# A change to a kernel

A Trainium2 kernel in raw Bass. Each change is traced through the code before it is run; then its result is given, and at the end why.

## The inputs

From the reference program:

~~~python
D_MODEL = 1024
BATCH = 1
SEQ = 256
DEPTH = 2
HEAD_DIM = 64
N_MIXERS = 4
GROUP_HEADS = D_MODEL // HEAD_DIM // N_MIXERS
GROUP_WIDTH = GROUP_HEADS * HEAD_DIM
MIX_WIDTH = N_MIXERS * GROUP_WIDTH
MLA_Q_RANK = 256
MLA_KV_RANK = 128
MLA_NOPE = 64
MLA_ROPE = 32
MLA_V = HEAD_DIM
DIL_CONFIGS = ((128, 1), (512, 4), (2048, 16))
DIFF_QK = HEAD_DIM // 2
DIFF_V = HEAD_DIM
D_FF_DENSE = 2816
N_EXPERTS = 8
TOP_K = 2
D_FF_EXPERT = 3584
N_DENSE = (DEPTH + 1) // 2
N_MOE = DEPTH // 2
ROPE_THETA = 10000.0
NORM_EPS = 1e-6
BLOCK = 128
NEG_INF = -1e30
IN_SIZES = (MLA_Q_RANK, MLA_KV_RANK, MLA_ROPE,
            GROUP_WIDTH, GROUP_WIDTH, GROUP_WIDTH,
            GROUP_WIDTH, GROUP_WIDTH, GROUP_WIDTH, GROUP_HEADS,
            GROUP_WIDTH, GROUP_WIDTH, GROUP_WIDTH)
IN_WIDTH = 2724
kernel_name = 'hybrid_parallel_group_decoder'
_drawn_inputs = setup_inputs
def setup_inputs(seed: int = 0) -> dict:
    key = jax.random.key(seed)
    ks = jax.random.split(key, 24)
    gain = lambda k, shape: 1.0 + _normal(k, shape, 0.01)
    return {
        'x': _normal(ks[0], (BATCH, SEQ, D_MODEL), 1.0),
        'g_mix': gain(ks[1], (DEPTH, D_MODEL)),
        'w_in': _normal(ks[2], (DEPTH, D_MODEL, IN_WIDTH), D_MODEL ** -0.5),
        'b_forget': _normal(ks[3], (DEPTH, GROUP_HEADS), 0.1),
        'g_q_lat': gain(ks[4], (DEPTH, MLA_Q_RANK)),
        'g_kv_lat': gain(ks[5], (DEPTH, MLA_KV_RANK)),
        'w_uq': _normal(ks[6], (DEPTH, MLA_Q_RANK, GROUP_HEADS * (MLA_NOPE + MLA_ROPE)), MLA_Q_RANK ** -0.5),
        'w_ukv': _normal(ks[7], (DEPTH, MLA_KV_RANK, GROUP_HEADS * (MLA_NOPE + MLA_V)), MLA_KV_RANK ** -0.5),
        'lambda_q1': _normal(ks[8], (DEPTH, DIFF_QK), 0.1),
        'lambda_k1': _normal(ks[9], (DEPTH, DIFF_QK), 0.1),
        'lambda_q2': _normal(ks[10], (DEPTH, DIFF_QK), 0.1),
        'lambda_k2': _normal(ks[11], (DEPTH, DIFF_QK), 0.1),
        'g_diff_sub': gain(ks[12], (DEPTH, DIFF_V)),
        'w_out': _normal(ks[13], (DEPTH, MIX_WIDTH, D_MODEL), MIX_WIDTH ** -0.5),
        'g_ffn': gain(ks[14], (DEPTH, D_MODEL)),
        'w_ffn_gate': _normal(ks[15], (N_DENSE, D_MODEL, D_FF_DENSE), D_MODEL ** -0.5),
        'w_ffn_up': _normal(ks[16], (N_DENSE, D_MODEL, D_FF_DENSE), D_MODEL ** -0.5),
        'w_ffn_down': _normal(ks[17], (N_DENSE, D_FF_DENSE, D_MODEL), D_FF_DENSE ** -0.5),
        'w_router': _normal(ks[18], (N_MOE, D_MODEL, N_EXPERTS), D_MODEL ** -0.5),
        'w_exp_gate': _normal(ks[19], (N_MOE, N_EXPERTS, D_MODEL, D_FF_EXPERT), D_MODEL ** -0.5),
        'w_exp_up': _normal(ks[20], (N_MOE, N_EXPERTS, D_MODEL, D_FF_EXPERT), D_MODEL ** -0.5),
        'w_exp_down': _normal(ks[21], (N_MOE, N_EXPERTS, D_FF_EXPERT, D_MODEL), D_FF_EXPERT ** -0.5),
        'g_final': gain(ks[22], (D_MODEL,)),
    }
def setup_inputs(seed=0):
    import zlib
    import numpy as np
    out = dict(_drawn_inputs(seed))
    spreads = {}
    factors = {'g_mix': 3.965,
     'g_q_lat': 8.0,
     'g_kv_lat': 8.0,
     'g_diff_sub': 16.034,
     'g_final': 31.929,
     'g_ffn': 5.279}
    for name, (base, spread) in spreads.items():
        noise = np.random.default_rng([zlib.crc32(name.encode()), seed]).standard_normal(out[name].shape)
        drawn = base * np.exp(spread * noise) if base else spread * noise
        out[name] = jnp.asarray(drawn.astype(out[name].dtype))
    for name, factor in factors.items():
        out[name] = (out[name] * factor).astype(out[name].dtype)
    return out
~~~

## The kernel

This version passes the check below. Parts that the changes do not touch are left out, as marked.

~~~python
import math
from contextlib import ExitStack
import concourse.bass as bass
import numpy as np
from concourse import mybir
F32 = mybir.dt.float32
F32R = mybir.dt.float32r
I32 = mybir.dt.int32
U32 = mybir.dt.uint32
ALU = mybir.AluOpType
ACT = mybir.ActivationFunctionType
AX = mybir.AxisListType
P = 128
D_MODEL, SEQ, DEPTH = 1024, 256, 2
TILES = SEQ // P
KC = D_MODEL // P
HEADS, HEAD_DIM = 4, 64
# ... lines 18 to 22 left out
D_FF, D_FF_EXPERT, EXPERTS = 2816, 3584, 8
# ... lines 24 to 32 left out
NZ = len(Z_COLS)
RING = 7
SLOT = 4096
FW = 512
FF_STEPS = -(-D_FF // FW)
EX_STEPS = D_FF_EXPERT // FW
# ... lines 39 to 43 left out
JOBS = (("D", 0, 8, 0, 128), ("D", 1, 4, 0, 256), ("D", 1, 4, 4, 256), ("A", 0, 4, 0, 128),
# ... lines 45 to 48 left out
YCOL = {"A": 0, "B": GROUP, "C": 2 * GROUP, "D": 3 * GROUP}
D_JOBS = 3
PE_ORDER = """
Z.0.0 Z.0.1 Z.1 Z.2.0 Z.2.1 Z.3 Z.4.0 Z.4.1 Z.5 Z.6 Z.7 LT.0 LT.1 Z.8.0 Z.8.1 Z.9 LM.0 LM.1 Z.10 Z.11
QD.0 QD.1 Z.12.0 Z.12.1 Z.13 S.0 Z.14 S.1 Z.15 S.2 Z.16.0 T.0.0 Z.16.1 Z.17 T.1.0 V.0 QA.0 QA.1 Z.18 QA.2 QA.3 Z.19
S.3 T.2.0 V.1 Z.20.0 Z.20.1 Z.21 T.3.0 S.4 V.2 QB.0 QB.1 Z.22 CS Z.23 T.4.0 S.5 V.3 T.4.1 QC.0 QC.1 S.6 QC.2 T.5.0 QC.3
V.4 S.7 Y0.0 Y0.1 T.6.0 V.5 W.24 T.6.1 W.25 S.8 T.7.0 V.6 W.26 W.27 YB T.8.0 V.7 T.8.1 W.28.0 YC.0 W.29.0 V.8
W.30.0 W.31.0 YC.1 W.28.1 W.30.1 NT.0 W.29.1 NT.1 NT.2
# ... lines 57 to 66 stand in the diff
""".split()
DVE_END = ("X.0 X.1 N.0 NTe.0 X.2 hTl.0 NTe.1 NTe.2 X.3 hTl.1 hTl.2 NTe.3 hTl.3 N.1 N.2 N.3".split(),
           "X.0 X.1 N.0 NTe.0 X.2 NTe.1 NTe.2 HN.0.0 HN.0.1 RT.0 X.3 PL.0 NTe.3 RT.1 HN.1.0 PL.1 HN.1.1 N.1 XL.0 XL.1 N.2 N.3".split())
# ... lines 70 to 76 stand in the diff
""".split()
ACT_END = ("N.0 hTh.0 hTh.1 hTh.2 hTh.3 N.1 SQ.0 SQ.1 N.2 N.3".split(),
           "N.0 SQ.0 N.1 SQ.1 N.2 N.3 XH.0 XH.1".split())
W_UNITS = [(0, (6, 7)), (0, (0, 1)), (1, (6, 7)), (1, (0, 1)), (0, (2, 3)), (1, (2, 3)), (0, (4, 5)), (1, (4, 5))]
MIX_UNITS = 4 * NZ + len(W_UNITS)
def step_of(text):
    name, *at = text.split(".")
    return name, [int(n) for n in at]
# ... lines 85 to 93 left out
def spot(k, s):
    g, _, n, _, _ = JOBS[k]
# ... lines 96 to 98 left out
def head_blocks(k):
    g, _, n, _, nk = JOBS[k]
    heads = range(n) if g != "D" else range(0, n, 2)
    nh = len(heads)
    all_ = [(spot(k, s), kb, kb * nh + i) for kb in range(nk // P) for i, s in enumerate(heads)]
# ... lines 104 to 107 left out
def _constants():
# ... lines 109 to 111 left out
    parts = [
# ... lines 113 to 123 left out
    for half in (16, 32):
        inv = np.float32(10000.0) ** (-np.arange(half, dtype=np.float32) / np.float32(half))
        for t in range(TILES):
            ang = (np.arange(P, dtype=np.float32)[:, None] + P * t) * inv[None, :].astype(np.float32)
            parts += [(f"cos{half}_{t}", np.cos(ang)), (f"sin{half}_{t}", np.sin(ang)),
                      (f"nsin{half}_{t}", -np.sin(ang))]
    at = 0
    for name, a in parts:
        CONST[name] = (at, a.shape[1])
        at += a.shape[1]
    return np.ascontiguousarray(np.concatenate([a for _, a in parts], axis=1).astype(np.float32))
CONSTANTS = _constants()
ALL = slice(None)
def plan_chunks(w):
    chunks = []
    def rows(src):
        return src.rearrange("(c p) f -> p c f", p=P)
    for l in range(DEPTH):
        for c in range(NZ):
            a, b = Z_COLS[c]
            if c == 2:
                chunks.append([(0, (2, HEADS * QK_A), ALL, rows(w["w_uq"][l])),
                               (2 * HEADS * QK_A, (1, 2 * GROUP), ALL, rows(w["w_ukv"][l]))])
            if c == 2:
                chunks.append([(0, (KC, b - a + HEADS), slice(0, b - a), rows(w["w_in"][l][:, a:b])),
                               (0, (KC, b - a + HEADS), slice(b - a, None),
                                rows(w["w_in"][l][:, FCOL:FCOL + HEADS]))])
            else:
                chunks.append([(0, (KC, b - a), ALL, rows(w["w_in"][l][:, a:b]))])
        for h in range(2):
            chunks.append([(0, (KC, FW), ALL, rows(w["w_out"][l][:, h * FW:(h + 1) * FW]))])
        if l == 0:
            for kind, s in ff_order(FF_STEPS):
                a, b = s * FW, min((s + 1) * FW, D_FF)
                if kind == "d":
                    chunks.append([(0, ((b - a) // P, D_MODEL), ALL, rows(w["w_ffn_down"][0][a:b, :]))])
                else:
# ... lines 161 to 172 stand in the diff
    out = []
    for s in range(steps):
        out += [("g", s), ("u", s)]
        if s:
            out.append(("d", s - 1))
    return out + [("d", steps - 1)]
UNITS = 4
# ... lines 180 to 185 left out
L_CHUNKS = NZ + 1 + 2
FF_AT = L_CHUNKS
L1_AT = L_CHUNKS + 3 * FF_STEPS
EX_AT = L1_AT + L_CHUNKS
# ... lines 190 to 192 left out
EX_POS = {c: i for i, c in enumerate(ff_order(EX_STEPS))}
FF_POS = {c: FF_AT + i for i, c in enumerate(ff_order(FF_STEPS))}
# ... lines 195 to 203 left out
FF_UNIT = {c: FF_BASE + sum(ff_quarters(s) for _, s in ff_order(FF_STEPS)[:i]) for i, c in enumerate(ff_order(FF_STEPS))}
# ... lines 205 to 213 left out
def chunk_slot(n):
    return SLOT_OF[n] if n < EX_AT else EX_SLOTS[(n - EX_AT) % RING]
def units_through(n):
    if FF_AT <= n < L1_AT:
        kind, s = ff_order(FF_STEPS)[n - FF_AT]
# ... lines 219 to 222 left out
    return mixer_unit(l, 4 * NZ + max(j for j, u in enumerate(W_UNITS) if u[0] == int(name[1])) + 1)
def build(nc, w, out):
    chunks = plan_chunks(w)
    assert len(chunks) == EX_AT
    landed, fill = [], [0] * RING
    for n, loads in enumerate(chunks):
# ... lines 229 to 234 left out
    for c in range(EX_CHUNKS):
        fill[chunk_slot(EX_AT + c)] += 16
        landed_ex.append(fill[chunk_slot(EX_AT + c)])
    EX_LAND = 16 * EX_CHUNKS // RING
    with ExitStack() as ctx:
        def sb(name, shape, dt=F32):
            return ctx.enter_context(nc.sbuf_tensor(name, shape, dt))
        def sem(name):
            return ctx.enter_context(nc.semaphore(name))
        ps = ctx.enter_context(nc.psum_tensor("ps", [P, 8, 512], F32))
        mixer_mem = ExitStack()
        def mx(name, shape, dt=F32):
            return mixer_mem.enter_context(nc.sbuf_tensor(name, shape, dt))
        ring_a = sb("ring_a", [P, RING_A, SLOT])
        split = sb("split", [P, UNITS, 2, 1024], F32R)
# ... lines 250 to 255 left out
        const = sb("const", [P, CONSTANTS.shape[1]])
# ... lines 257 to 267 left out
        rstd = sb("rstd", [P, 6, TILES])
# ... lines 269 to 283 left out
        route = sb("route", [P, 4, TILES])
# ... lines 285 to 296 left out
        E = mx("E", [P, 2, 1024])
        pT = mx("pT", [P, 2, 8, P])
        qA = z[:, :, 0:HEADS * QK_A]
        latn = E[:, :, :].rearrange("p a b -> p (a b)")[:, 0:TILES * 384].rearrange("p (t n) -> p t n", t=TILES)
# ... lines 301 to 331 left out
        z0_in = [sem(f"z0_in{u}") for u in range(4)]
# ... lines 333 to 345 left out
        def per_layer(name):
            return [sem(f"{name}_{l}") for l in range(DEPTH)]
# ... lines 348 to 390 left out
        logit_ps, top_done, route_exp, chosen_done = sem("logit_ps"), sem("top_done"), sem("route_exp"), sem("chosen_done")
# ... lines 392 to 420 left out
        def bc(ap, axis, shape):
            return ap.unsqueeze(axis).to_broadcast(shape)
# ... lines 423 to 425 left out
        def mixer_part(l, j):
# ... lines 427 to 433 left out
            return n, ks, wid, slot_view(n, 0, (KC, wid))[:, ks[0]:ks[0] + 2, :]
        def slot_view(n, first, shape):
            a, b = shape
            return slot_buf(n)[:, first:first + a * b].rearrange("p (a b) -> p a b", a=a)
        def score_places(k):
            g, _, n, _, _ = JOBS[k]
            banks = ps[:, 2 if g == "D" else 4:6, :]
            return banks.rearrange("p a b -> p (a b)").rearrange("p (s n) -> p s n", s=n)
        def ex_unit(u, cols=1024):
            return split[:, u % UNITS, 0, 0:cols], split[:, u % UNITS, 1, 0:cols]
        def as_block(ap, n):
            return ap.rearrange("p (a b) -> p a b", a=n)
        def ff_parts(kind, s):
            n, nq = FF_POS[(kind, s)], ff_quarters(s)
            if kind == "d":
                w_c = slot_view(n, 0, (nq, D_MODEL))
                return [(FF_UNIT[(kind, s)] + q, w_c[:, q:q + 1, :]) for q in range(nq)]
            w_c = slot_view(n, 0, (KC, nq * P))
            return [(FF_UNIT[(kind, s)] + q, w_c[:, :, q * P:(q + 1) * P]) for q in range(nq)]
        def ex_part(c, u):
            return slot_buf(EX_AT + c)[:, u * 1024:(u + 1) * 1024]
# ... lines 455 to 464 left out
        def _(sp):
            def slot_free(n):
                k = chunk_slot(n)
                before = [m for m in range(min(n, EX_AT)) if chunk_slot(m) == k]
                l = 0 if n < L1_AT else 1
                if k >= RING_A and not any(m >= (FF_AT if l == 0 else EX_AT) for m in before):
                    sp.wait_ge(y_done[l], NJ)
                if before:
                    m = before[-1]
                    if m in (mixer_chunk(0, "LM"), mixer_chunk(1, "LM")):
                        sp.wait_ge(lm_ps[0 if m < FF_AT else 1], 2 * TILES)
                    else:
                        sp.wait_ge(lo_done, units_through(m))
            def load(n):
                slot_free(n)
                for first, shape, cols, src in chunks[n]:
                    sp.dma_start(slot_view(n, first, shape)[:, :, cols], src).then_inc(slot_in[chunk_slot(n)], 16)
            def load_x(t):
                sp.dma_start(x[:, t, :], w["x"][0].rearrange("(t p) d -> p t d", p=P)[:, t, :]).then_inc(x_in[t], 16)
            load_x(0)
            head = CONST["ident"][1]
            first = [(const[:, 0:head], w["const"][:, 0:head])]
            for name in ("g_mix", "g_ffn"):
                a = GAIN_AT[name]
                first.append((g_rows[a:a + DEPTH * KC, :], w[name].rearrange("l (c p) -> (l c) p", p=P)))
            for l in range(DEPTH):
                a = GAIN_AT["latent"] + 3 * l
                first += [(g_rows[a:a + 2, :], w["g_q_lat"][l].rearrange("(c p) -> c p", p=P)),
                          (g_rows[a + 2:a + 3, :], w["g_kv_lat"][l].rearrange("(c p) -> c p", p=P))]
# ... lines 494 to 506 stand in the diff
            for i, name in enumerate(("lambda_q1", "lambda_k1", "lambda_q2", "lambda_k2")):
                small.append((lam_in[:, i, :, :].rearrange("p l n -> p (l n)"),
                              w[name].rearrange("l n -> (l n)").partition_broadcast(P)))
# ... lines 510 to 516 stand in the diff
            down_w = w["w_exp_down"].rearrange("l e (q p) d -> p (l e q) d", p=P)
            FQ = D_FF_EXPERT // P
            def expert_chunk(i, e, c):
                n = EX_AT + c
                if c < RING:
                    slot_free(n)
                sp.wait_ge(lo_done, i * EX_UNITS + (EX_BASE + 4 * (c - RING + 1)))
                kind, s = ff_order(EX_STEPS)[c % EX_CHUNKS]
                if kind == "d":
                    dst = slot_view(n, 0, (4, D_MODEL))
                    src = down_w[:, bass.ds(e * FQ + 4 * s, 4), :]
                else:
                    dst = slot_view(n, 0, (KC, FW))
                    src = (gate_w if kind == "g" else up_w)[:, bass.ds(e * KC, KC), s * FW:(s + 1) * FW]
                sp.dma_start(dst, src).then_inc(slot_in[chunk_slot(n)], 16)
            def expert_items(first):
                with sp.Fori(first, first + EXPERTS - 1) as i:
                    for c in range(1, EX_CHUNKS):
                        expert_chunk(i, i - first, c)
                    expert_chunk(i, i - first + 1, EX_CHUNKS)
                last = first + EXPERTS - 1
                for c in range(1, EX_CHUNKS):
                    expert_chunk(last, EXPERTS - 1, c)
            def store(r):
                for t in range(TILES):
                    sp.wait_ge(out_ready, r * TILES + t + 1)
                    sp.dma_start(out[0].rearrange("(t p) d -> p t d", p=P)[:, t, :], hn[:, t, :]).then_inc(stored, 16)
            expert_chunk(0, 0, 0)
            expert_items(0)
            sp.wait_ge(count_done, 1)
            count = sp.value_load(most_i[0:1, 0:1], min_val=0, max_val=SEQ)
            store(0)
            sp.wait_ge(stored, 16 * TILES)
            for r in range(1, ROUNDS):
                with sp.If(count > r * SLOTS):
                    expert_chunk(r * EXPERTS - 1, 0, EX_CHUNKS)
                    expert_items(r * EXPERTS)
                    store(r)
                    sp.wait_ge(stored, 16 * TILES * (r + 1))
        @block.gpsimd
        def _(pool):
# ... lines 558 to 562 left out
            def rsqrt_mean(dst, src, n, width, signal):
                link(pool.tensor_scalar(dst, src, 1.0 / n, EPS, ALU.mult, ALU.add))
                pool.tensor_tensor(dst, dst, half_neg[:, 0:width], ALU.pow).then_inc(signal, 1)
            def norm(n):
                for t in range(TILES):
                    pool.wait_ge(sq_done, TILES * n + t + 1)
                    rsqrt_mean(rstd[:, n, t:t + 1], sumsq[:, n, t:t + 1], D_MODEL, 1, rstd_done)
            def rope_b_tile(l, t):
                shape = [P, 2 * HEADS, HEAD_DIM // 2]
# ... lines 572 to 574 left out
                for i in range(2):
                    pool.tensor_tensor(a[:, :, i, :], v[:, :, i, :], bc(cst(f"cos32_{t}"), 1, shape), ALU.mult)
                pool.tensor_tensor(b[:, :, 0, :], v[:, :, 1, :], bc(cst(f"nsin32_{t}"), 1, shape), ALU.mult)
                link(pool.tensor_tensor(b[:, :, 1, :], v[:, :, 0, :], bc(cst(f"sin32_{t}"), 1, shape), ALU.mult))
# ... lines 579 to 670 left out
        def _(act):
# ... lines 672 to 686 left out
            def mixer_high(l, j):
                v = mixer_unit(l, j)
                n, _, wid, src = mixer_part(l, j)
                if n == 0:
                    act.wait_ge(z0_in[j], 16)
# ... lines 692 to 696 left out
            def mixer(l):
                def z_chunk(c, t):
# ... lines 699 to 705 left out
                    rms = rstd[:, 2 * l, t:t + 1]
                    if c == 2:
                        act.activation(z[:, t, FCOL:FCOL + HEADS], ps[:, t, b - a:b - a + HEADS], ACT.Copy, scale=rms)
                    if c == NZ - 1:
                        act.activation(kC[:, t, :, 0:HEAD_DIM], as_block(ps[:, t, 0:GROUP], HEADS), ACT.Copy,
                                       scale=rms).then_inc(aug_done[l], 1)
                        a += GROUP
                    first = Z_COLS[c][0]
                    act.activation(z[:, t, a:b], ps[:, t, a - first:b - first], ACT.Copy,
                                   scale=rms).then_inc(z_done[l], 1)
                def exps(k):
                    act.wait_ge(max_done[l], k + 1)
                    _, _, n, _, nk = JOBS[k]
                    for s in range(n):
                        e = E[:, k % 2, s * nk:(s + 1) * nk]
                        ins = act.activation(e, e, ACT.Exp, bias=neg_max[:, k, s:s + 1],
# ... lines 722 to 728 left out
                def y_high(n):
# ... lines 730 to 738 left out
                    elif step == "Y0":
                        act.activation(yTs[:, 0, 6:8, tok], src[:, 0:2], ACT.Copy, scale=g_sub[:, l:l + 1])
# ... lines 741 to 743 left out
                def latent_products(step, t):
                    if step == "LMq":
# ... lines 746 to 753 left out
                for text in ACT_START[l] + ACT_ORDER:
                    step, at = step_of(text)
                    if step == "H":
# ... lines 757 to 765 left out
                    elif step == "E":
                        z_chunk(at[0], at[1])
                    elif step == "LAM" and l == 0:
                        act.wait_ge(lam_sum, 1)
                        act.activation(lam_s[:, :, :], lam_s[:, :, :], ACT.Exp).then_inc(lam_exp, 1)
                    elif step in ("LMq", "LMk"):
                        latent_products(step, at[0])
                    elif step == "FX":
                        act.wait_ge(f_in[l], 1)
                        link(act.activation(fg[:, 3], fg[:, 2], ACT.Exp))
# ... lines 776 to 782 left out
                for text in ACT_END[l]:
# ... lines 784 to 792 left out
                    elif step == "N":
                        expert_chunk(0, 0, at[0], at[0] + 1)
            def dense_chunk(kind, s, first=0, last=4):
# ... lines 796 to 798 left out
                for v, src in ff_parts(kind, s)[first:last]:
                    if v >= UNITS:
                        act.wait_ge(unit_done, v + 1 - UNITS)
                    dst = ex_unit(v, src.shape[1] * src.shape[2])[0]
                    act.activation(as_block(dst, src.shape[1]), src, ACT.Copy).then_inc(hi_done, 1)
            def expert_chunk(i, c, first=0, last=4):
                if first == 0:
                    act.wait_ge(slot_in[chunk_slot(EX_AT + c)],
                                i * EX_LAND + (landed_ex[c % EX_CHUNKS] + (c // EX_CHUNKS) * EX_LAND))
                for u in range(first, last):
                    v = EX_BASE + 4 * c + u
                    act.wait_ge(unit_done, i * EX_UNITS + (v + 1 - UNITS))
                    act.activation(ex_unit(v)[0], ex_part(c, u), ACT.Copy).then_inc(hi_done, 1)
            def high(n, b, src):
                t, half = tile_half(n, b)
                act.activation(hTs[:, 0, 4 * half:4 * half + 4, t * P:(t + 1) * P], src, ACT.Copy).then_inc(hTh_done, 1)
            def high_hT(n, b):
                t, half = tile_half(n, b)
# ... lines 817 to 823 stand in the diff
                    for what, j in after.get(n, ()):
                        nq = ff_quarters(j)
                        if what == "silu":
                            act.wait_ge(ff_gd, j + 1)
                            act.activation(ff_act[:, 0:nq * SEQ], ff_act[:, 0:nq * SEQ], ACT.Silu).then_inc(ff_sd, 1)
                        elif what == "parts":
                            act.wait_ge(ff_ad, j + 1)
                            if j:
                                act.wait_ge(unit_done, FF_UNIT[("d", j - 1)] + ff_quarters(j - 1))
                            act.activation(acts[:, 0, 0:nq * SEQ], ff_act[:, 0:nq * SEQ], ACT.Copy).then_inc(ff_ah, 1)
            def silu(n):
# ... lines 835 to 842 left out
                               ACT.Copy).then_inc(acth_done, 1)
            def first_high(half):
                if half:
                    act.wait_ge(xg_ps, 1)
                else:
                    act.wait_ge(first_ps, 1)
                at = slice(4 * half, 4 * half + 4)
                act.activation(xgTs[0][:, 0, at], xg_bank()[:, at], ACT.Copy).then_inc(xgh_done if half else first_h, 1)
# ... lines 851 to 856 stand in the diff
                    act.wait_ge(meta_in, 16 * ROUNDS)
                    if i == LAST_ITEM + 1:
                        act.wait_ge(stored, 16 * TILES)
                    elif scatters_before(i):
                        act.wait_ge(scattered, 16 * scatters_before(i))
                act.activation(ex_out[:, xcols(h)], ps[:, 2 + h, :], ACT.Copy, scale=gate_of(i)).then_inc(eo_done, 1)
            def expert_items(first):
                after = tasks(EX_STEPS)
                last = first + EXPERTS - 1
                for i in range(first, last + 1):
                    for c in range(1, EX_CHUNKS):
                        if c == 1 and i > first:
# ... lines 869 to 874 stand in the diff
                            expert_chunk(i, c, 1, 4)
                        else:
                            expert_chunk(i, c)
                        for what, j in after.get(c, ()):
                            if what == "silu":
                                silu(i * EX_STEPS + j)
                            elif what == "parts" and j < EX_STEPS - 1:
                                act_high(i * EX_STEPS + j)
                        if c == TURN_AT + 1 and i < last:
                            token_high(i + 1)
                    if i < last:
                        expert_chunk(i, EX_CHUNKS)
                    put_out(i, 0)
                if last != LAST_ITEM:
                    put_out(last, 1)
            def final_squares(n):
                for t in range(TILES):
                    if n == 2 * DEPTH:
                        act.wait_ge(x_done, 2 * (n - 1) + t + 1)
                    else:
# ... lines 895 to 907 stand in the diff
            count = act.value_load(most_i[0:1, 0:1], min_val=0, max_val=SEQ)
            for r in range(1, ROUNDS):
                with act.If(count > r * SLOTS):
                    expert_chunk(r * EXPERTS, 0)
                    token_high(r * EXPERTS)
                    expert_items(r * EXPERTS)
                    final_squares(2 * DEPTH + r)
        @block.vector
        def _(dve):
# ... lines 917 to 921 left out
            def turned(n, b):
# ... lines 923 to 928 left out
            def token_rows(t, h):
                dve.wait_ge(grow_in, 16)
                dve.wait_ge(rstd_done, TILES * 3 + t + 1)
                dve.scalar_tensor_tensor(hn[:, t, xcols(h)], x[:, t, xcols(h)], rstd[:, 3, t:t + 1], g_row[:, xcols(h)],
                                         ALU.mult, ALU.mult).then_inc(hn_done, 1)
            def mixer_low(l, j):
                v = mixer_unit(l, j)
                _, _, wid, src = mixer_part(l, j)
# ... lines 937 to 939 left out
            def rope(v, n, half, t):
                a = tmp_a[:, 0:n * 2 * half].rearrange("p (h i d) -> p h i d", h=n, i=2)
                b = tmp_b[:, 0:n * 2 * half].rearrange("p (h i d) -> p h i d", h=n, i=2)
                for i in range(2):
                    dve.tensor_tensor(a[:, :, i, :], v[:, :, i, :],
                                      bc(cst(f"cos{half}_{t}"), 1, [P, n, half]), ALU.mult)
                dve.tensor_tensor(b[:, :, 0, :], v[:, :, 1, :],
                                  bc(cst(f"nsin{half}_{t}"), 1, [P, n, half]), ALU.mult)
                link(dve.tensor_tensor(b[:, :, 1, :], v[:, :, 0, :],
                                       bc(cst(f"sin{half}_{t}"), 1, [P, n, half]), ALU.mult))
                return dve.tensor_tensor(v, a, b, ALU.add)
            def mixer(l):
# ... lines 952 to 954 left out
                def latents():
                    dve.wait_ge(z_done[l], 2)
                    for t in range(TILES):
                        for i, (a, n) in enumerate(((CQ, Q_RANK), (CKV, KV_RANK))):
# ... lines 959 to 991 left out
                def mask(k):
                    g, t, n, _, nk = JOBS[k]
                    dve.wait_ge(s_ps[l], k + 1)
                    m = cst("dilated" if g == "B" else "causal")[:, SEQ - nk:]
                    e = E[:, k % 2, 0:n * nk].rearrange("p (s n) -> p s n", s=n)
# ... lines 997 to 1001 left out
                def combine(k):
                    _, _, n, _, nk = JOBS[k]
# ... lines 1004 to 1009 left out
                    e = E[:, k % 2, 0:n * nk].rearrange("p (m i r n) -> p m i r n", m=2, i=2, n=nk)
# ... lines 1011 to 1018 left out
                def output(k):
                    g, t, n, s0, _ = JOBS[k]
# ... lines 1021 to 1023 left out
                    dst = y[:, t, c0:c0 + nh * HEAD_DIM]
                    dve.wait_ge(pv_ps[l], k + 1)
                    if g == "D":
                        r = row_inv[:, k, 0:n].rearrange("p (m i r) -> p m i r", m=2, i=2)[:, :, 0, :]
                        ins = dve.tensor_tensor(dst.rearrange("p (r m d) -> p r m d", m=2, d=HEAD_DIM),
                                                o.rearrange("p (r m d) -> p r m d", m=2, d=HEAD_DIM),
                                                bc(r.rearrange("p m r -> p r m"), 3, [P, n // 4, 2, HEAD_DIM]), ALU.mult)
                    elif g == "B":
                        ins = dve.tensor_tensor(dst.rearrange("p (b a d) -> p a b d", a=2, b=2),
# ... lines 1033 to 1035 left out
                    else:
                        ins = dve.tensor_tensor(dst.rearrange("p (h d) -> p h d", h=nh),
# ... lines 1038 to 1092 left out
                    ins.then_inc(x_done if h else x_half[l], 1)
                yd = y[:, :, 3 * GROUP:].rearrange("p t (h d) -> p t h d", h=HEADS)
                ropes = [0]
                for text in DVE_START[l] + DVE_ORDER:
                    step, at = step_of(text)
                    if step == "L":
                        mixer_low(l, at[0])
                    elif step == "turned":
# ... lines 1101 to 1107 stand in the diff
                        dve.tensor_copy(empty_i[:, :], cst("empty")).then_inc(empty_done, 1)
                    elif step == "LAT":
                        latents()
                    elif step == "LAMB" and l == 0:
                        lambdas()
                    elif step == "LTe":
                        latents_turned(at[0])
                    elif step == "RD":
                        rope_d(at[0])
                    elif step == "RA":
                        rope_a(at[0])
                    elif step in ("QDe", "QBe"):
# ... lines 1120 to 1122 left out
                    elif step == "FG":
# ... lines 1124 to 1145 left out
                for text in DVE_END[l]:
# ... lines 1147 to 1149 left out
                    elif step == "NTe":
                        turned(2 * l + 1, at[0])
                    elif step == "hTl":
# ... lines 1153 to 1163 left out
                    elif step == "N":
                        expert_chunk(0, 0, at[0], at[0] + 1)
            def low(dst, src, high, signal):
                dve.tensor_tensor(dst, src, high.bitcast(F32), ALU.subtract).then_inc(signal, 1)
            def dense_chunk(kind, s, first=0, last=4):
                for v, src in ff_parts(kind, s)[first:last]:
                    n = src.shape[1]
                    high, lo = ex_unit(v, n * src.shape[2])
                    dve.wait_ge(hi_done, v + 1)
                    low(as_block(lo, n), src, as_block(high, n), lo_done)
            def expert_chunk(i, c, first=0, last=4):
                for u in range(first, last):
                    v = EX_BASE + 4 * c + u
                    high, lo = ex_unit(v)
                    dve.wait_ge(hi_done, i * EX_UNITS + (v + 1))
                    low(lo, ex_part(c, u), high, lo_done)
            def low_hT(n, b):
                t, half = tile_half(n, b)
                dve.wait_ge(hTh_done, 4 * n + b + 1)
                at = (slice(4 * half, 4 * half + 4), slice(t * P, (t + 1) * P))
                low(hTs[:, 1, at[0], at[1]], hT[:, at[0], at[1]], hTs[:, 0, at[0], at[1]], hTl_done)
            def dense_ff():
                dve.wait_ge(rstd_done, TILES * 2)
# ... lines 1187 to 1193 stand in the diff
                    for what, j in after.get(n, ()):
                        nq = ff_quarters(j)
                        if what == "silu":
                            if j == 0:
                                dve.wait_ge(r_ps, 1)
                                link(dve.tensor_copy(r_row, ps[:, 7, 0:SEQ]))
                            dve.wait_ge(unit_done, FF_UNIT[("g", j)] + nq)
# ... lines 1201 to 1205 left out
                        elif what == "act":
# ... lines 1207 to 1211 left out
                        elif what == "parts":
# ... lines 1213 to 1217 left out
                for t in range(TILES):
                    for h in range(2):
# ... lines 1220 to 1223 left out
                        ins = dve.scalar_tensor_tensor(x[:, t, xcols(h)], ps[:, 4 + 2 * t + h, :], rstd[:, 1, t:t + 1],
# ... lines 1225 to 1239 left out
            def slot_facts():
                dve.tensor_tensor(route[:, 0, :], top[:, :, 1], top[:, :, 0], ALU.subtract).then_inc(top_done, 1)
                dve.tensor_tensor(hot[:, 1], chosen[:, :, :], hot[:, 0], ALU.subtract)
                for j in range(2):
                    ins = dve.scalar_tensor_tensor(slots[:, j], place[:, :, :], float(EXPERTS),
                                                   bc(cst("iota8_m8"), 1, [P, TILES, EXPERTS]), ALU.mult, ALU.add)
                link(ins)
                for j in range(2):
                    ins = dve.tensor_tensor(slots[:, j], slots[:, j], hot[:, j], ALU.mult)
                link(ins)
                link(dve.tensor_reduce(slot_f[:, :, :], slots[:, :, :, :], AX.X, ALU.add))
                dve.tensor_copy(slot_i[:, :, :], slot_f[:, :, :])
                for j in range(2):
                    for k in range(2):
                        dve.tensor_copy(facts[:, j, :, k], cst("token"))
                dve.wait_ge(route_exp, TILES)
                link(dve.tensor_scalar(route[:, 2, :], route[:, 1, :], 1.0, None, ALU.add))
                gates = facts[:, :, :, 2].bitcast(F32)
                link(dve.reciprocal(gates[:, 0, :], route[:, 2, :]))
                dve.tensor_tensor(gates[:, 1, :], route[:, 1, :], gates[:, 0, :], ALU.mult).then_inc(slots_done, 1)
            def count_tokens():
                dve.wait_ge(count_ps, 1)
                link(dve.tensor_reduce(most[:, :], ps[:, 2, 0:EXPERTS], AX.X, ALU.max))
                dve.tensor_copy(most_i[:, :], most[:, :]).then_inc(count_done, 1)
# ... lines 1264 to 1291 left out
            def expert_items(first):
                after = tasks(EX_STEPS)
                last = first + EXPERTS - 1
                for i in range(first, last + 1):
                    for c in range(1, EX_CHUNKS):
                        now = dict((what, i * EX_STEPS + j) for what, j in after.get(c, ()) if what != "silu")
                        if c == EX_CHUNKS - 1:
                            expert_chunk(i, c, 0, 1)
                            act_low(i * EX_STEPS + EX_STEPS - 1)
# ... lines 1301 to 1306 stand in the diff
                        if "parts" in now:
                            act_low(now["parts"])
                        if c == TURN_AT + 2 and i < last:
                            token_low(i + 1)
                        if c == TURN_AT and i == LAST_ITEM:
                            back_rows()
                    if i < last:
                        expert_chunk(i, EX_CHUNKS)
# ... lines 1315 to 1324 left out
            def final_rows(n):
                dve.wait_ge(grow_in, 32)
                for t in range(TILES):
                    dve.wait_ge(rstd_done, TILES * n + t + 1)
                    dve.scalar_tensor_tensor(hn[:, t, :], x[:, t, :], rstd[:, n, t:t + 1], g_row[:, :],
# ... lines 1330 to 1346 left out
            dve.wait_ge(g_done, 1)
            for l in range(DEPTH):
                a = GAIN_AT["g_diff_sub"] + l
                ins = dve.tensor_scalar(g_sub[:, l:l + 1], g_cols[:, a:a + 1], 1.0 - (0.8 - 0.6 * math.exp(-0.3 * l)), None,
                                        ALU.mult)
            ins.then_inc(g_done, 1)
            for l in range(DEPTH):
# ... lines 1354 to 1361 stand in the diff
            dve.wait_ge(count_done, 1)
            count = dve.value_load(most_i[0:1, 0:1], min_val=0, max_val=SEQ)
            for r in range(1, ROUNDS):
                with dve.If(count > r * SLOTS):
                    expert_chunk(r * EXPERTS, 0)
                    token_low(r * EXPERTS)
                    expert_items(r * EXPERTS)
                    final_rows(2 * DEPTH + r)
        @block.tensor
        def _(pe):
# ... lines 1372 to 1390 left out
            def three(dst, a, b, first, last):
                for i, (ia, ib) in enumerate(((0, 0), (0, 1), (1, 0))):
                    ins = pe.matmul(dst, a[ia], b[ib], start=(first and i == 0), stop=(last and i == 2))
                return ins
            def mixer(l):
# ... lines 1396 to 1399 left out
                def mixer_parts(j):
                    v = mixer_unit(l, j)
                    _, ks, wid, _ = mixer_part(l, j)
                    pe.wait_ge(lo_done, v + 1)
                    return ks, wid, [as_block(p, 2) for p in ex_unit(v, 2 * wid)]
                def z_unit(j, tiles=range(TILES)):
                    c, u = divmod(j, 4)
                    ks, wid, parts = mixer_parts(j)
# ... lines 1408 to 1410 left out
                    for t in tiles:
# ... lines 1412 to 1417 left out
                        for i, k in enumerate(ks):
                            ins = three(ps[:, t, 0:wid], [hTs[:, p, k, t * P:(t + 1) * P] for p in range(2)],
                                        [p[:, i, :] for p in parts], k == 0, k == KC - 1)
# ... lines 1421 to 1424 left out
                def w_unit(j, tiles=range(TILES)):
                    h, _ = W_UNITS[j - 4 * NZ]
                    ks, _, parts = mixer_parts(j)
# ... lines 1428 to 1434 left out
                    for t in tiles:
                        if j >= MIX_UNITS - 2:
                            pe.wait_ge(bt_done[l], BATCH["YC"][t] + 1)
                        ins = y_times_w(h, t, ks, parts)
# ... lines 1439 to 1449 left out
                def y_times_w(h, t, ks, parts):
                    for i, k in enumerate(ks):
                        ins = three(ps[:, W_BANK[h][t], :], [yTs[:, p, k, t * P:(t + 1) * P] for p in range(2)],
                                    [p[:, i, :] for p in parts], k == Y_FIRST[0], k == 5)
# ... lines 1454 to 1476 left out
                def transposed(k, b):
                    g, _, _, _, nk = JOBS[k]
# ... lines 1479 to 1486 left out
                    for i, (s, kb, _) in enumerate(head_blocks(k)[b]):
                        ins = pe.transpose(ps[:, 7, i * P:(i + 1) * P],
                                           E[:, k % 2, s * nk + kb * P:s * nk + (kb + 1) * P], ident)
                    ins.then_inc(pt_ps[l], 1)
                def times_values(k):
                    g, _, n, s0, nk = JOBS[k]
# ... lines 1493 to 1509 left out
                for text in PE_ORDER + PE_END[l]:
# ... lines 1511 to 1530 left out
                    elif step == "LM":
# ... lines 1532 to 1534 left out
                        w_uq = slot_view(n, 0, (2, HEADS * QK_A))
                        w_ukv = slot_view(n, 2 * HEADS * QK_A, (1, 2 * GROUP))
# ... lines 1537 to 1579 left out
                    elif step in ("Y0", "YC"):
# ... lines 1581 to 1587 left out
                        for c, k in enumerate(Y_COLS[step]):
                            ins = pe.transpose(bank[:, c * P:(c + 1) * P], y[:, t, k * P:(k + 1) * P], ident)
                        ins.then_inc(bt_ps[l], 1)
                    elif step == "YB":
                        pe.wait_ge(y_done[l], 7)
                        bank = batch(BATCH["YB"][0])
                        for c, k in enumerate(Y_REST):
# ... lines 1595 to 1604 left out
            def dense_ff():
                pe.wait_ge(hTl_done, 7)
                def down(q, t, h, parts, first, last):
                    a = q * SEQ + t * P
                    return three(ps[:, 4 + 2 * t + h, :], [acts[:, i, a:a + P] for i in range(2)],
                                 [p[:, xcols(h)] for p in parts], first, last)
                def last_down(nq):
                    units = []
                    for q in range(nq):
                        v = FF_UNIT[("d", FF_STEPS - 1)] + q
                        pe.wait_ge(lo_done, v + 1)
                        units.append(ex_unit(v))
                    for t in range(TILES):
                        for h in range(2):
                            for q, parts in enumerate(units):
                                ins = down(q, t, h, parts, False, q == nq - 1)
# ... lines 1621 to 1624 left out
                for kind, s in ff_order(FF_STEPS):
# ... lines 1626 to 1632 left out
                    if (kind, s) == ("d", FF_STEPS - 1):
                        last_down(nq)
                        continue
                    for q in range(nq):
# ... lines 1637 to 1643 left out
                        parts = ex_unit(v)
                        if kind == "d":
                            for t in range(TILES):
                                for h in range(2):
                                    ins = down(q, t, h, parts, s == 0 and q == 0, False)
                        else:
                            first = 0 if kind == "g" else 2
                            dst = ps[:, first + q // 2, (q % 2) * SEQ:(q % 2 + 1) * SEQ]
                            for k in range(KC):
                                if (kind, s, q, k) == ("g", 0, 0, 4):
                                    pe.wait_ge(hTl_done, 8)
                                ins = three(dst, [p[:, k * P:(k + 1) * P] for p in parts],
# ... lines 1656 to 1693 left out
            def product(i, kind, j):
# ... lines 1695 to 1697 left out
                for u in range(4):
                    if (n, kind, u) == (0, "g", 2):
                        pe.wait_ge(xgT_done, 1)
                    parts = unit(i, EX_POS[(kind, j)], u)
                    for k in range(2):
                        ins = three(ps[:, bank, :], [xgTs[i % 2][:, h, 2 * u + k, :] for h in range(2)],
                                    [p[:, k * FW:(k + 1) * FW] for p in parts],
# ... lines 1705 to 1713 left out
            def down(i, j, quarters):
# ... lines 1715 to 1720 left out
                for q in quarters:
                    parts = unit(i, EX_POS[("d", j)], q)
                    for h in range(2):
                        ins = three(ps[:, 2 + h, :], [ex_actTs[n % 2][:, p, q, :] for p in range(2)],
                                    [p[:, xcols(h)] for p in parts],
                                    j == 0 and q == 0, j == EX_STEPS - 1 and q == 3)
                    ins.then_inc(unit_done, 1)
            def expert_items(first):
                after = tasks(EX_STEPS)
                last = first + EXPERTS - 1
                for i in range(first, last + 1):
# ... lines 1732 to 1735 left out
                    for c, (kind, s) in enumerate(ff_order(EX_STEPS)):
                        if c == TURN_AT and i < last:
# ... lines 1738 to 1746 left out
                        for what, j in after.get(c, ()):
                            if what == "act" and j < EX_STEPS - 1:
# ... lines 1749 to 1781 left out
def kernel(**inputs):
# ... lines 1783 to 1787 left out
    w = {n: nc.dram_tensor(f"in_{n}", a.shape, F32, kind="ExternalInput").ap() for n, a in arrays.items()}
# ... lines 1789 to 1793 left out
~~~

## The check

Each version is built for the chip and then run in the instruction-level simulator with its race detector on. The run must end, and the outputs must be finite and agree with the reference within bounds. A version can fail by a data race, a semaphore race, a deadlock, NaN or inf, wrong values, a read of memory that it has not written, or a refusal by the build. The simulator fills memory that was never written with NaN and refuses most reads of bytes that still belong to an earlier tile.

## Change 1, to the kernel above

~~~diff
--- before.py
+++ after.py
@@ -57,10 +57,10 @@
 """.split()
 PE_END = ("W.31.1 NT.3".split(),
           "LG.0.0 LG.0.1 W.31.1 LG.1.0 RK.0 NT.3 LG.1.1 RK.1 XG.0 XG.1".split())
-DVE_START = ("turned.0 turned.1 L.0 hTl.0 turned.2 hTl.1 turned.3 L.1 hTl.2 hTl.3 L.2 L.3 LAMS".split(),
+DVE_START = ("turned.0 turned.1 L.0 hTl.0 turned.2 hTl.1 turned.3 L.1 hTl.2 hTl.3 L.2 L.3".split(),
              "turned.0 turned.1 hTl.0 turned.2 hTl.1 turned.3 hTl.2 hTl.3 L.2 L.3".split())
 DVE_ORDER = """
-L.4 L.5 L.6 L.7 EMPTY LAT L.8 L.9 LAMB LTe.0 LTe.1 L.10 L.11 RD.0 RD.1 L.12 L.13 RA.0 RA.1 QDe.0 QDe.1 FG L.14 L.15
+L.4 L.5 L.6 L.7 EMPTY LAT LAMS L.8 L.9 LTe.0 LTe.1 L.10 L.11 LAMB RD.0 RD.1 L.12 L.13 RA.0 RA.1 QDe.0 QDe.1 FG L.14 L.15
 M.0 L.16 M.1 C.0 L.17 F2 C.1 L.18 M.2 L.19 O.0 QAe.0 QAe.1 QAe.2 QAe.3 C.2 L.20 L.21 M.3 O.1 L.22 L.23 M.4 QBe.0 O.2 QBe.1 CSe
 L.24 L.25 ND I.3 M.5 O.3 QCe.0 QCe.1 M.6 QCe.2 QCe.3 I.4 O.4 YL.0 YL.1 L.26 L.27 M.7 I.5 O.5 M.8 I.6 O.6 L.28 L.29 YL.2
 I.7 O.7 L.30 L.31 YL.3 I.8 O.8 YL.4
@@ -70,7 +70,7 @@
 ACT_START = ("H.0 hTh.0 hTh.1 H.1 hTh.2 H.2 hTh.3 SQ.0 SQ.1 H.3".split(),
              "H.0 H.1 hTh.0 hTh.1 hTh.2 H.2 hTh.3 SQ.0 SQ.1 H.3".split())
 ACT_ORDER = """
-H.4 E.0.0 H.5 E.0.1 H.6 H.7 LAM H.8 H.9 E.1.0 E.1.1 H.10 H.11 LMq.0 LMk.0 LMq.1 H.12 LMk.1 H.13 E.2.0 E.2.1 H.14 H.15 FX
+H.4 E.0.0 H.5 E.0.1 H.6 H.7 H.8 H.9 LAM E.1.0 E.1.1 H.10 H.11 LMq.0 LMk.0 LMq.1 H.12 LMk.1 H.13 E.2.0 E.2.1 H.14 H.15 FX
 H.16 H.17 X.0 E.3.0 E.3.1 X.1 P.0.0 H.18 H.19 P.1.0 X.2 H.20 H.21 E.4.0 E.4.1 P.2.0 X.3 H.22 H.23 P.3.0 X.4 H.24 H.25
 E.5.0 E.5.1 P.4.0 P.4.1 X.5 H.26 H.27 P.5.0 X.6 YH.0 YH.1 P.6.0 P.6.1 X.7 P.7.0 X.8 H.28 H.29 YH.2 P.8.0 P.8.1 H.30 H.31
 YH.3 YH.4
@@ -161,12 +161,12 @@
                     src = w["w_ffn_gate"] if kind == "g" else w["w_ffn_up"]
                     chunks.append([(0, (KC, b - a), ALL, rows(src[0][:, a:b]))])
     return chunks
-def tasks(steps):
+def tasks(steps, last=2):
     order = ff_order(steps)
     out = {}
     for j in range(steps):
         at = order.index(("u", j))
-        for what, n in (("silu", at), ("act", at + 1), ("parts", at + 2)):
+        for what, n in (("silu", at), ("act", at + 1), ("parts", at + (2 if j < steps - 1 else last))):
             out.setdefault(min(n, len(order) - 1), []).append((what, j))
     return out
 def ff_order(steps):
@@ -494,13 +494,13 @@
             a = GAIN_AT["g_diff_sub"]
             first += [(g_rows[a:a + DEPTH, h * HEAD_DIM:(h + 1) * HEAD_DIM], w["g_diff_sub"]) for h in range(2)]
             assert 16 * len(first) == FIRST_IN
-            for dst, src in first:
+            for i, (dst, src) in enumerate(first):
                 sp.dma_start(dst, src).then_inc(first_in, 16)
-            load_x(1)
-            (_, shape, _, src), = chunks[0]
-            for u in range(4):
-                sp.dma_start(slot_view(0, 0, shape)[:, 2 * u:2 * u + 2, :], src[:, 2 * u:2 * u + 2, :]).then_inc(z0_in[u], 16)
+                if i == 0:
+                    load_x(1)
+            load(1)
             sp.dma_start(const[:, head:], w["const"][:, head:]).then_inc(const_in, 16)
+            load(2)
             small = [(w_r[:, :, :], w["w_router"][0].rearrange("(c p) e -> p c e", p=P)),
                      (b_f[:, :, :].rearrange("p l h -> p (l h)"),
                       w["b_forget"].rearrange("l h -> (l h)").partition_broadcast(P))]
@@ -510,7 +510,7 @@
             assert 16 * len(small) == SMALL_IN
             for dst, src in small:
                 sp.dma_start(dst, src).then_inc(small_in, 16)
-            for n in range(1, EX_AT):
+            for n in range(3, EX_AT):
                 load(n)
             gate_w = w["w_exp_gate"].rearrange("l e (c p) f -> p (l e c) f", p=P)
             up_w = w["w_exp_up"].rearrange("l e (c p) f -> p (l e c) f", p=P)
@@ -817,7 +817,7 @@
                 act.wait_ge(hT_done, 4 * n + b + 1)
                 high(n, b, hT[:, 4 * half:4 * half + 4, t * P:(t + 1) * P])
             def dense_ff():
-                after = tasks(FF_STEPS)
+                after = tasks(FF_STEPS, 1)
                 for n, (kind, s) in enumerate(ff_order(FF_STEPS)):
                     if n:
                         dense_chunk(kind, s)
@@ -851,6 +851,10 @@
             def token_high(i):
                 act.wait_ge(xg_ps, i + 1)
                 act.activation(xgTs[i % 2][:, 0], xg_bank(), ACT.Copy).then_inc(xgh_done, 1)
+            def gate_exps():
+                act.wait_ge(top_done, 1)
+                for t in range(TILES):
+                    act.activation(route[:, 1, t:t + 1], route[:, 0, t:t + 1], ACT.Exp, scale=rstd[:, 3, t:t + 1]).then_inc(route_exp, 1)
             def put_out(i, h):
                 if h == 0:
                     act.wait_ge(unit_done, (i + 1) * EX_UNITS + EX_BASE)
@@ -869,6 +873,10 @@
                             expert_chunk(i, c, 0, 1)
                             put_out(i - 1, 1)
                             expert_chunk(i, c, 1, 4)
+                        elif (i, c) == (0, 1):
+                            expert_chunk(i, c, 0, 3)
+                            gate_exps()
+                            expert_chunk(i, c, 3, 4)
                         elif c == EX_CHUNKS - 1:
                             expert_chunk(i, c, 0, 1)
                             act_high(i * EX_STEPS + EX_STEPS - 1)
@@ -895,13 +903,13 @@
                         act.wait_ge(x_back[t], 16 * (n - 2 * DEPTH + 1))
                         act.wait_ge(scattered, 16 * scatters_before(ITEMS))
                     squares(n, t)
+            (_, shape, _, src), = chunks[0]
+            for u in range(4):
+                act.dma_start(slot_view(0, 0, shape)[:, 2 * u:2 * u + 2, :], src[:, 2 * u:2 * u + 2, :]).then_inc(z0_in[u], 16)
             for l in range(DEPTH):
                 mixer(l)
                 if l == 0:
                     dense_ff()
-            act.wait_ge(top_done, 1)
-            for t in range(TILES):
-                act.activation(route[:, 1, t:t + 1], route[:, 0, t:t + 1], ACT.Exp, scale=rstd[:, 3, t:t + 1]).then_inc(route_exp, 1)
             expert_items(0)
             final_squares(2 * DEPTH)
             act.wait_ge(count_done, 1)
@@ -1101,7 +1109,7 @@
                         turned(2 * l, at[0])
                     elif step == "hTl":
                         low_hT(2 * l, at[0])
-                    elif step == "LAMS":
+                    elif step == "LAMS" and l == 0:
                         lambda_sums()
                     elif step == "EMPTY" and l == 0:
                         dve.wait_ge(const_in, 16)
@@ -1187,7 +1195,7 @@
                 for t in range(TILES):
                     ins = dve.tensor_scalar(r_wide[:, t, :], ones, rstd[:, 1, t:t + 1], None, ALU.mult)
                 ins.then_inc(r_cast, 1)
-                after = tasks(FF_STEPS)
+                after = tasks(FF_STEPS, 1)
                 for n, (kind, s) in enumerate(ff_order(FF_STEPS)):
                     if n:
                         dense_chunk(kind, s)
@@ -1301,6 +1309,9 @@
                             expert_chunk(i, c, 1, 4)
                             continue
                         expert_chunk(i, c, 0, 3)
+                        if (i, c) == (0, 1):
+                            slot_facts()
+                            count_tokens()
                         if "act" in now:
                             act_times(now["act"])
                         expert_chunk(i, c, 3, 4)
@@ -1354,8 +1365,6 @@
                 mixer(l)
                 if l == 0:
                     dense_ff()
-            slot_facts()
-            count_tokens()
             expert_items(0)
             add_last()
             final_rows(2 * DEPTH)
~~~

### Trace

1. Hunks in diff order.
 - `DVE_START[0]` loses `LAMS`. `DVE_ORDER` gains it after `LAT`, and `LAMB` moves behind `L.11`. Semaphores: lam_sum, lam_exp, small_in.
 - `ACT_ORDER`: `LAM` moves behind `H.9`.
 - `tasks` gets `last`, the offset of "parts" for the final step.
 - SP: `load_x(1)` comes after the first const load. The z0 loads leave, `load(1)` and `load(2)` come earlier, and the loop starts at 3.
 - ACT and DVE `dense_ff` use `tasks(FF_STEPS, 1)`. Buffers: ff_act, acts.
 - `gate_exps` is a function, called at item 0, chunk 1, after three units.
 - ACT issues the four chunk 0 loads into slot 0, with z0_in[u].
 - `LAMS` is guarded by `l == 0`.
 - DVE: `slot_facts`, `count_tokens` move to item 0, chunk 1, after three units. They read ps bank 2 and signal top_done, slots_done, count_done.

2. Can the new place of `LAMS` close a cycle with `LAM`? DVE runs L.4 to L.7, EMPTY, LAT, LAMS, then L.8. ACT runs H.4, E.0.0, H.5, E.0.1, H.6 to H.9, then LAM with `act.wait_ge(lam_sum, 1)`. `LAT` waits `z_done[l]` for 2, signalled by E.0.0 and E.0.1, both in front of LAM. With four split units, H.8 needs unit 4 finished and H.9 unit 5. Those need L.4 and L.5, ahead of LAMS. Nothing DVE needs before LAMS stands behind LAM on ACT, as far as printed waits show. That direction closes.

3. The other direction is `LAMB`, which waits on the exponentials. DVE reaches it after L.8, L.9, LTe.0, LTe.1, L.10, L.11. H.10 and H.11 stand behind LAM on ACT; LAM needs only LAMS, which is earlier on DVE. LTe needs PE's LT.0 and LT.1, which follow Z.7 and depend on LAT. E.1.0 waits for Z.7. No arrow points back. The first reader of the lambdas is `combine`, C.0, far behind LAMB.

4. Does layer 1 run `LAMS` twice? `DVE_ORDER` serves both layers, and the guard `elif step == "LAMS" and l == 0` stops the second. With l = 1 the text falls down the elif chain as `EMPTY` and `LAMB` do, so `lam_sum` reaches only 1. The body of `lambda_sums` is left out. Any scratch it shares with `latn` in E cannot be excluded from the print; no printed line puts it there.

5. Could a DVE reader have leaned on the early `LAMS` for small_in? Between the old and new places stand only L.n, turned, hTl, EMPTY and LAT. EMPTY waits const_in itself. L.n read slots and `split`. The gain rows are in `first`, counted by first_in, not by small_in. FG, where the forget bias enters, is still behind LAMS.

6. SP loads. Chunks are Z0 = 0, Z1 = 1, the latent pair = 2, Z2 = 3. `load(1)` then `load(2)` run `slot_free`. Their order relative to one another and to chunk 3 is kept, so the slot_in increments per slot arrive in the same program order. Neither has a wait on earlier work, since no earlier chunk is in its slot. const_in and small_in have their own semaphores, and x_in is per tile. The DMA page of the Trainium skill says queue order does not order completion, so what matters is that every reader waits its semaphore; moving issues changes none of those totals. `enumerate(first)` yields i = 0 once, so `load_x(1)` is issued once.

7. Chunk 0 on ACT. `chunks[0]` holds one tuple, since c = 0 takes the else branch, so the unpacking holds. A plain fp32 copy from the ACT queue is hardware-generated DMA, which the DMA page allows. Each goes to rows 2u and 2u+1 of slot 0 with `z0_in[u]` +16, and `mixer_high` has `act.wait_ge(z0_in[j], 16)` for n == 0. The issues precede `mixer(0)` on ACT, so that wait does not stand before its own DMA. Is the next SP load of slot 0 ordered behind ACT's writes? SP waits `lo_done` for `units_through(0)`; each low waits hi_done, whose instruction waited z0_in. The chain is complete.

8. Dense parts. FF_STEPS = 6, so the order has 18 entries: g0, u0, g1, u1, d0, ..., u5 at 15, d4 at 16, d5 at 17. For j = 0, parts stay at 3. For j = 3, u3 is at 9 and parts at 11. For j = 5, silu is at 15, act at 16, and parts move from 17 to 16. The list at 16 is appended act, then parts.

9. Does this deadlock at 16? ACT makes the highs of d4, then waits `ff_ad` for 6 and `unit_done` for the four d4 units. DVE makes the lows of d4, does act 5 (silu 5 was done at 15), then parts 5, which needs ACT's `ff_ah`. PE's d4 needs those lows and the step 4 parts from 14. So PE can finish d4 without ACT, ACT then writes acts[:, 0], and DVE follows. The highs of d5 come after on ACT and only DVE's lows of d5 and PE's `last_down` need them.

10. Does the earlier write meet PE's d4 reads of `acts`? ACT keeps `act.wait_ge(unit_done, FF_UNIT[("d", j - 1)] + ff_quarters(j - 1))`, so the high half is safe. The low half on DVE subtracts acts[:, 0] and therefore follows ff_ah; the waiting lines, 1213 to 1217, are left out, but their code is not altered and DVE's parts still follow its act.

11. Router work on item 0. DVE at (0, 1): lows of units 0 to 2, then `slot_facts` signals top_done and waits route_exp for 2. ACT at (0, 1): highs of units 0 to 2, then `gate_exps` waits top_done. ACT's three highs require chunk 0 units 0 to 2 finished on PE. DVE's three lows need only those highs. ACT gives both exponentials before the high of unit 3, and DVE needs unit 3 only after both functions. The handshake closes. `c == 1 and i > first` is false for i = 0, so the new ACT branch is reached; later rounds have i of 8 or more.

12. Does PE need slots_done or count_done before chunk 0's products? Lines 1656 to 1693 and 1732 to 1735 are left out. Item 0's tokens come through XG, XH and XL in the END lists, which already stood before `slot_facts`, so they do not depend on it. Item 1's turn is at `TURN_AT`, whose value is not printed; only a turn ahead of chunk 1 would trouble it. A printed count wait on PE does not exist.

13. Bank 2 is read by `count_tokens`. Can PE overwrite it now? `down` writes `ps[:, 2 + h, :]`, first for d0, chunk 4. That needs lows of chunk 4, behind `count_tokens` on DVE. The products of g0 and u0 may now overlap the read. Their bank is computed in left-out lines, but downs accumulate in banks 2 and 3 from d0 to d6 with g and u products between, so a product bank of 2 or 3 would destroy the sum. The overlap is thus with other banks, which the PSUM page of the Trainium skill permits. ACT's `put_out` of bank 2 is at the item's end.

14. Other readers: `put_out` waits meta_in before `gate_of`, and SP, ACT and DVE wait count_done or follow it before `value_load`. `gate_exps` reads rstd[:, 3] after top_done, behind DVE's `token_rows` waits on rstd_done.

15. Weighing. No printed line gives a fault. The riskiest new access is the bank 2 read among running products, closed by DVE's order before the lows of chunk 4. Residual risk lies in an unseen PE wait on count_done or scratch in `lambda_sums`. The forecast is a pass.

Verdict before the run: it passes the check (chance of passing: 87 in 100).

### Result

The version passed the check.

## Why change 1 passed

A near version deadlocked:

~~~text
DeadlockException: Deadlock detected!
simulate(): machine quiescent with 54 timeline(s) still parked — deadlock:
  core 0 I-12802: parked on SemWait { wait: SyncWait { sync_type: semaphore, id: 195, ant_name: Some("lo_done"), wait_mode: sem_ge_imm, wait_value: Some(135), wait_reg: None }, receive_overhead_ns: 29 }
  core 0 I-1282
~~~

From that version to this one:

~~~diff
--- before.py
+++ after.py
@@ -852,4 +852,8 @@
                 act.wait_ge(xg_ps, i + 1)
                 act.activation(xgTs[i % 2][:, 0], xg_bank(), ACT.Copy).then_inc(xgh_done, 1)
+            def gate_exps():
+                act.wait_ge(top_done, 1)
+                for t in range(TILES):
+                    act.activation(route[:, 1, t:t + 1], route[:, 0, t:t + 1], ACT.Exp, scale=rstd[:, 3, t:t + 1]).then_inc(route_exp, 1)
             def put_out(i, h):
                 if h == 0:
@@ -870,4 +874,8 @@
                             put_out(i - 1, 1)
                             expert_chunk(i, c, 1, 4)
+                        elif (i, c) == (0, 1):
+                            expert_chunk(i, c, 0, 3)
+                            gate_exps()
+                            expert_chunk(i, c, 3, 4)
                         elif c == EX_CHUNKS - 1:
                             expert_chunk(i, c, 0, 1)
@@ -903,7 +911,4 @@
                 if l == 0:
                     dense_ff()
-            act.wait_ge(top_done, 1)
-            for t in range(TILES):
-                act.activation(route[:, 1, t:t + 1], route[:, 0, t:t + 1], ACT.Exp, scale=rstd[:, 3, t:t + 1]).then_inc(route_exp, 1)
             expert_items(0)
             final_squares(2 * DEPTH)
~~~

The fragile place is the handshake between DVE's `slot_facts` and ACT's `gate_exps`. DVE calls `slot_facts` at item 0, chunk 1, after `expert_chunk(i, c, 0, 3)`, whose lows each wait `hi_done`. Inside, it signals `top_done` and waits `route_exp` for 2. The line that keeps this right is ACT's branch `elif (i, c) == (0, 1)`: `expert_chunk(i, c, 0, 3)` comes before `gate_exps()`.

The near version kept `act.wait_ge(top_done, 1)` in front of `expert_items(0)`. ACT waited there with no high of chunk 1 made, while DVE waited for the first of those highs before it could reach `slot_facts`. Neither could move.

The message agrees. `W.24` as the first `W_UNITS` entry gives 4 * NZ = 24, so a mixer has 32 units. The dense block has 3 * 22 = 66, so the experts start at 32 + 66 + 32 = 130, if the bases left out simply add up. Chunk 0 brings `lo_done` to 134, and the parked wait for 135 asks for the first low of chunk 1. Its engine is not named. SP's expert loads wait `lo_done` for the base plus a multiple of 4, which 135 is not, so it is most likely PE, waiting for that unit downstream of the cycle.

The deciding rule comes from the code: each engine's stream runs its waits in program order.

On a chip. No chip run of this version is shown, and a pass in the simulator leaves that open.

The trace in hindsight. The forecast was right. Step 11 decided it: both engines do three units of chunk 1, then exchange `top_done` and `route_exp`, and unit 3 comes after on both. That is exactly what the near version lacked on ACT. One detail of step 5 is wrong, without effect on its conclusion: `turned` and `hTl` stand before the old place of `LAMS`, so only L.4 to L.7, EMPTY and LAT lie between the two places. Step 11 also passes over `dve.wait_ge(count_ps, 1)` in `count_tokens`, whose signal on PE is not printed; the pass shows that it arrives. Step 13 rested on a product bank computed in left-out lines and inferred it from the accumulation in banks 2 and 3. Step 12 rested on unseen PE lines and an unprinted `TURN_AT`, and step 4 left the scratch of `lambda_sums` open. The pass settles these three doubts for the simulator's check: no unseen PE wait closed a cycle, and no race was reported on bank 2 or the lambda scratch.

To carry over. When a block with a two-way handshake is moved into an engine's unit stream, place the partner's half so that the units each side does before its wait need nothing the partner does after its own.
